# A change to a kernel

A Trainium2 kernel in Tile for eight cores. Each change is traced through the code before it is run; then its result is given, and at the end why.

## The reference

~~~python
import jax, jax.numpy as jnp
from jax import lax
import numpy as np
D_MODEL = 1024
BATCH = 1
SEQ = 1024
DEPTH = 1
CHUNK = 64
CONV_WIDTH = D_MODEL
CONV_GROUPS = 16
CONV_K = 3
LRU_WIDTH = D_MODEL
LRU_HEADS = 16
LRU_HEAD_DIM = LRU_WIDTH // LRU_HEADS
LRU_CONV_K = 4
LRU_C = 8.0
D_FF = ((-(-8 * D_MODEL // 3)) + 255) // 256 * 256
RMS_EPS = 1e-6
IN_WIDTHS = (CONV_WIDTH, CONV_WIDTH, CONV_WIDTH, LRU_WIDTH, LRU_WIDTH, D_MODEL, D_MODEL)
IN_TOTAL = sum(IN_WIDTHS)
SPLIT_POINTS = tuple(int(v) for v in np.cumsum(IN_WIDTHS)[:-1])
kernel_name = "hybrid_shortconv_rglru_gated_merge"
def rmsnorm(x, g):
    xf = x.astype(jnp.float32)
    var = jnp.mean(xf * xf, axis=-1, keepdims=True)
    return (xf * lax.rsqrt(var + RMS_EPS) * g.astype(jnp.float32)).astype(x.dtype)
def causal_depthwise_conv(x, w, b=None):
    K = w.shape[0]
    S = x.shape[1]
    xp = jnp.pad(x, ((0, 0), (K - 1, 0), (0, 0)))
    y = xp[:, 0:S] * w[0]
    for k in range(1, K):
        y = y + xp[:, k:k + S] * w[k]
    if b is not None:
        y = y + b
    return y
def rg_lru(x, w_a, b_a, w_x, b_x, lam):
    Bsz, S, W = x.shape
    f32 = jnp.float32
    xf = x.astype(f32)
    xh = xf.reshape(Bsz, S, LRU_HEADS, LRU_HEAD_DIM)
    r = jax.nn.sigmoid(jnp.einsum('bshd,hde->bshe', xh, w_a.astype(f32)).reshape(Bsz, S, W) + b_a.astype(f32))
    i = jax.nn.sigmoid(jnp.einsum('bshd,hde->bshe', xh, w_x.astype(f32)).reshape(Bsz, S, W) + b_x.astype(f32))
    log_a = -LRU_C * r * jax.nn.softplus(-lam.astype(f32))
    a = jnp.exp(log_a)
    b = jnp.sqrt(-jnp.expm1(2.0 * log_a)) * (i * xf)
    n_chunks = S // CHUNK
    a_c = a.reshape(Bsz, n_chunks, CHUNK, W)
    b_c = b.reshape(Bsz, n_chunks, CHUNK, W)
    def combine(left, right):
        a_l, b_l = left
        a_r, b_r = right
        return a_l * a_r, a_r * b_l + b_r
    a_cum, h_loc = lax.associative_scan(combine, (a_c, b_c), axis=2)
    def step(h_prev, inp):
        a_cum_k, h_loc_k = inp
        h = h_loc_k + a_cum_k * h_prev[:, None, :]
        return h[:, -1], h
    h0 = jnp.zeros((Bsz, W), f32)
    _, hs = lax.scan(step, h0, (jnp.moveaxis(a_cum, 1, 0), jnp.moveaxis(h_loc, 1, 0)))
    return jnp.moveaxis(hs, 0, 1).reshape(Bsz, S, W).astype(x.dtype)
def setup_float32(seed: int = 0) -> dict:
    key = jax.random.key(0)
    ks = jax.random.split(key, 24)
    f32 = jnp.float32
    nrm = lambda k, shape, fan_in: jax.random.normal(k, shape, f32) * (fan_in ** -0.5)
    x = jax.random.normal(ks[0], (BATCH, SEQ, D_MODEL), f32)
    ln1_g = 1.0 + 0.02 * jax.random.normal(ks[1], (DEPTH, D_MODEL), f32)
    w_in = nrm(ks[2], (DEPTH, D_MODEL, IN_TOTAL), D_MODEL)
    conv_a_w = nrm(ks[3], (DEPTH, CONV_K, CONV_WIDTH), CONV_K)
    conv_b_w = nrm(ks[4], (DEPTH, LRU_CONV_K, LRU_WIDTH), LRU_CONV_K)
    conv_b_b = 0.02 * jax.random.normal(ks[5], (DEPTH, LRU_WIDTH), f32)
    lru_wa = nrm(ks[6], (DEPTH, LRU_HEADS, LRU_HEAD_DIM, LRU_HEAD_DIM), LRU_HEAD_DIM)
    lru_ba = 0.02 * jax.random.normal(ks[7], (DEPTH, LRU_WIDTH), f32)
    lru_wx = nrm(ks[8], (DEPTH, LRU_HEADS, LRU_HEAD_DIM, LRU_HEAD_DIM), LRU_HEAD_DIM)
    lru_bx = 0.02 * jax.random.normal(ks[9], (DEPTH, LRU_WIDTH), f32)
    u = jax.random.uniform(ks[10], (DEPTH, LRU_WIDTH), f32, 0.9, 0.999)
    s = u ** (1.0 / LRU_C)
    lru_lambda = jnp.log(s) - jnp.log1p(-s)
    w_out_a = nrm(ks[11], (DEPTH, CONV_WIDTH, D_MODEL), CONV_WIDTH)
    w_out_b = nrm(ks[12], (DEPTH, LRU_WIDTH, D_MODEL), LRU_WIDTH)
    gate_bias = 0.02 * jax.random.normal(ks[13], (DEPTH, 2, D_MODEL), f32)
    w_o = nrm(ks[14], (DEPTH, D_MODEL, D_MODEL), D_MODEL)
    ln2_g = 1.0 + 0.02 * jax.random.normal(ks[15], (DEPTH, D_MODEL), f32)
    w_ffn_gate = nrm(ks[16], (DEPTH, D_MODEL, D_FF), D_MODEL)
    w_ffn_up = nrm(ks[17], (DEPTH, D_MODEL, D_FF), D_MODEL)
    w_ffn_down = nrm(ks[18], (DEPTH, D_FF, D_MODEL), D_FF)
    final_g = 1.0 + 0.02 * jax.random.normal(ks[19], (D_MODEL,), f32)
    return {"x": x, "ln1_g": ln1_g, "w_in": w_in, "conv_a_w": conv_a_w,
            "conv_b_w": conv_b_w, "conv_b_b": conv_b_b, "lru_wa": lru_wa,
            "lru_ba": lru_ba, "lru_wx": lru_wx, "lru_bx": lru_bx,
            "lru_lambda": lru_lambda, "w_out_a": w_out_a, "w_out_b": w_out_b,
            "gate_bias": gate_bias, "w_o": w_o, "ln2_g": ln2_g,
            "w_ffn_gate": w_ffn_gate, "w_ffn_up": w_ffn_up,
            "w_ffn_down": w_ffn_down, "final_g": final_g}
def reference_float32(x, ln1_g, w_in, conv_a_w, conv_b_w, conv_b_b, lru_wa, lru_ba,
              lru_wx, lru_bx, lru_lambda, w_out_a, w_out_b, gate_bias, w_o,
              ln2_g, w_ffn_gate, w_ffn_up, w_ffn_down, final_g):
    for l in range(DEPTH):
        h = rmsnorm(x, ln1_g[l])
        proj = h @ w_in[l]
        b_a, c_a, x_a, x_b, g_b, gate_a_logit, gate_b_logit = jnp.split(proj, SPLIT_POINTS, axis=-1)
        y_a = b_a * causal_depthwise_conv(c_a * x_a, conv_a_w[l])
        u_b = causal_depthwise_conv(x_b, conv_b_w[l], conv_b_b[l])
        y_b = rg_lru(u_b, lru_wa[l], lru_ba[l], lru_wx[l], lru_bx[l], lru_lambda[l])
        y_b = y_b * jax.nn.gelu(g_b)
        merged = (jax.nn.sigmoid(gate_a_logit + gate_bias[l, 0]) * (y_a @ w_out_a[l])
                  + jax.nn.sigmoid(gate_b_logit + gate_bias[l, 1]) * (y_b @ w_out_b[l]))
        x = x + merged @ w_o[l]
        h = rmsnorm(x, ln2_g[l])
        x = x + (jax.nn.silu(h @ w_ffn_gate[l]) * (h @ w_ffn_up[l])) @ w_ffn_down[l]
    return rmsnorm(x, final_g)
_drawn_inputs = setup_float32
def setup_float32(seed=0):
    import zlib
    import numpy as np
    out = dict(_drawn_inputs(seed))
    spreads = {}
    factors = {'ln1_g': 2.743,
     'lru_ba': 59.662,
     'lru_bx': 54.703,
     'gate_bias': 8.0,
     'ln2_g': 12.072,
     'final_g': 8.047,
     'conv_b_b': 4.791}
    for name, (base, spread) in spreads.items():
        noise = np.random.default_rng([zlib.crc32(name.encode()), seed]).standard_normal(out[name].shape)
        drawn = base * np.exp(spread * noise) if base else spread * noise
        out[name] = __import__('jax').numpy.asarray(drawn.astype(out[name].dtype))
    for name, factor in factors.items():
        out[name] = (out[name] * factor).astype(out[name].dtype)
    return out
def setup_inputs():
    return {k: jnp.asarray(v).astype(jnp.bfloat16) for k, v in setup_float32(0).items()}
def reference(**inputs):
    out = reference_float32(**{k: v.astype(jnp.float32) for k, v in inputs.items()})
    return jax.tree.map(lambda v: v.astype(jnp.bfloat16), out)
~~~

## The kernel

This version passes the check below.

~~~python
from concourse import bass, mybir
from concourse.libnrt import (
    PhysicalAddress,
    get_dma_mask_from_physical,
    logical_to_physical_core_id,
)
from concourse.kernels.custom_comms.operand import DstId, remote_transfer
from concourse.masks import make_identity
BF = mybir.dt.bfloat16
F32 = mybir.dt.float32
ACTF = mybir.ActivationFunctionType
ALU = mybir.AluOpType
D = 1024
S = 1024
P = 128
KB = 8
DFF2 = 1408
JB = 11
EPS = 1e-6
MESH = ("core_b", "hbm")
def input_shard_spec():
    return {
        "x": (None, "core_a", None),
        "conv_a_w": (None, None, MESH),
        "conv_b_w": (None, None, MESH),
        "conv_b_b": (None, MESH),
        "lru_wa": (None, MESH, None, None),
        "lru_ba": (None, MESH),
        "lru_wx": (None, MESH, None, None),
        "lru_bx": (None, MESH),
        "lru_lambda": (None, MESH),
        "gate_bias": (None, None, MESH),
        "w_ffn_gate": (None, None, "hbm"),
        "w_ffn_up": (None, None, "hbm"),
        "w_ffn_down": (None, "hbm", None),
    }
def _phys(arm, r):
    base = arm.logical - arm.logical % 8
    return logical_to_physical_core_id(base + r, arm.node_id_4, trn_type="TRN2")
def _split(mask, n, taken=0):
    free = [e for e in range(16) if (mask & ~taken) >> e & 1][:n]
    assert len(free) == n
    return sum(1 << e for e in free)
def kernel(tc, ins, outs):
    nc = tc.nc
    out = outs[0]
    V, A, G, T, SY = nc.vector, nc.scalar, nc.gpsimd, nc.tensor, nc.sync
    x = ins["x"][0]
    w_in = ins["w_in"][0]
    E = mybir.EngineType
    from contextlib import ExitStack
    with ExitStack() as es:
        pp = es.enter_context(tc.sbuf_pool(name="persist", bufs=1))
        ps = es.enter_context(tc.psum_pool(name="ps", bufs=8))
        def bank(dtype=F32, shape=None):
            return ps.tile(shape or [P, 512], dtype, tag="bank", name="bank")
        rxb = pp.tile([P, 2, 4], BF, name="rxb")
        rta = pp.tile([P, 2, 4], BF, name="rta")
        rhl = pp.tile([P, 2], F32, name="rhl")
        txb = pp.tile([P, 2, 4], BF, name="txb")
        tta = pp.tile([P, 2, 4], BF, name="tta")
        thl = pp.tile([P, 2], F32, name="thl")
        rya = pp.tile([P, 8, P], BF, name="rya")
        ryb = pp.tile([P, 8, 2, P], BF, name="ryb")
        rg = pp.tile([P, 8, P], BF, name="rg")
        rh = pp.tile([P, 640], F32, name="rh")
        rp = pp.tile([P, D], BF, name="rp")
        fin = pp.tile([P, 8, D], BF, name="fin")
        yas = pp.tile([P, 4, 2, P], BF, name="yas")
        ybs = pp.tile([P, 4, 2, 2, P], BF, name="ybs")
        gsend = pp.tile([P, 4, 2, P], BF, name="gsend")
        hsend = pp.tile([P, 640], F32, name="hsend")
        g2h = pp.tile([P, 8], F32, name="g2h")
        ident = pp.tile([P, P], BF, name="ident")
        ones = pp.tile([P, P], BF, name="ones")
        prow = pp.tile([64, P], BF, name="prow")
        prow1 = pp.tile([8, P], BF, name="prow1")
        ln1c = pp.tile([P, 8], BF, name="ln1c")
        par = pp.tile([P, 64], F32, name="par")
        mhalf = pp.tile([P, 4], F32, name="mhalf")
        xo = pp.tile([P, D], BF, name="xo")
        woa = pp.tile([P, KB, D], BF, name="woa")
        wob = pp.tile([P, KB, D], BF, name="wob")
        wo = pp.tile([P, KB, D], BF, name="wo")
        wg = pp.tile([P, KB, DFF2], BF, name="wg")
        cc = es.enter_context(
            tc.collective(
                replica_groups=[list(range(8))],
                shared_outs=[rxb[:], rta[:], rhl[:], rya[:], ryb[:], rg[:], rh[:], rp[:], fin[:]],
                sems=16,
            )
        )
        sya, syb, sg, sh, spp = cc.sems[:5]
        sfin = cc.sems[5:13]
        sxb, sta, shl = cc.sems[13:16]
        es.enter_context(
            tc.manual_schedule(engines={E.PE, E.Activation, E.DVE, E.Pool, E.SP})
        )
        p1 = es.enter_context(ExitStack())
        q = p1.enter_context(tc.sbuf_pool(name="ph1", bufs=1))
        q2 = p1.enter_context(tc.sbuf_pool(name="ph1b", bufs=2))
        qx = p1.enter_context(tc.sbuf_pool(name="phx", bufs=4))
        V.memset(prow[:], 0.0)
        make_identity(nc, ident[:])
        V.memset(ones[:], 1.0)
        wz = q.tile([P, 512], BF, name="wz")
        V.memset(wz[:], 0.0)
        V.memset(mhalf[:], -0.5)
        wst = q.tile([P, 2, 2, P], BF, name="wst")
        V.memset(wst[:], 0.0)
        xbp = q.tile([P, 2, 516], BF, name="xbp")
        tap = q.tile([P, 2, 516], BF, name="tap")
        for t in (xbp, tap):
            V.memset(t[:, :, 0:4], 0.0)
        cst = q.tile([P, 8, 2], F32, name="cst")
        dmy = q.tile([P, 8], F32, name="dmy")
        flag = q.tile([P, 1], F32, name="flag")
        V.memset(dmy[:], 1.0)
        at = {}
        xt = {}
        TS = (3, 0, 1, 2)
        for n, t in enumerate(TS):
            xt[t] = qx.tile([P, D], BF, name="xr", tag="xr")
            SY.dma_start(out=xt[t][:], in_=x[t * P : (t + 1) * P, :])
            if n == 0:
                SY.dma_start(out=prow1[:], in_=ins["ln1_g"][0].rearrange("(k c) -> k c", c=P))
        win = [q.tile([P, KB, 2 * P], BF, name=f"win{g}") for g in (3, 1, 2, 0, 4, 5, 6)]
        w4 = w_in.rearrange("(k p) c -> p k c", p=P)
        XB, CA, XA, BA, GB, GTA, GTB = 3, 1, 2, 0, 4, 5, 6
        win = [win[(XB, CA, XA, BA, GB, GTA, GTB).index(g)] for g in range(7)]
        pid = nc.partition_id(engines=[E.SP, E.Activation])
        big = [
            A.dma_start(
                out=win[XB][:, k : k + 4], in_=w4[:, k : k + 4, bass.ds(pid % 4 * (2 * P) + XB * D, 2 * P)]
            )
            for k in (0, 4)
        ]
        grp = pid % 4
        def params(items, eng=G):
            for nm, ap, n in items:
                r0 = at.setdefault("n", 0)
                eng.dma_start(out=prow[r0 : r0 + n, :], in_=ap.rearrange("i (b c) -> (i b) c", c=P))
                at[nm] = r0
                at["n"] = r0 + n
        params(
            (
                ("gb", ins["conv_b_w"][0], 8),
                ("bb", ins["conv_b_b"][:, :], 2),
                ("ga", ins["conv_a_w"][0], 6),
                ("lam", ins["lru_lambda"][:, :], 2),
                ("ba", ins["lru_ba"][:, :], 2),
                ("bx", ins["lru_bx"][:, :], 2),
            ),
        )
        def pcol(nm, b, i=0):
            j = at[nm] + 2 * i + b
            return par[:, j : j + 1]
        xT = q.tile([P, 4, KB, P], BF, name="xT")
        xw = q.tile([P, 4, KB, P], BF, name="xw")
        def load(o, i, depth=4):
            d = SY.dma_start(out=o, in_=i)
            if len(big) >= depth:
                tc.add_manual_dep(
                    d.ins,
                    big[-depth].ins.name,
                    mybir.DependencyInfo(mybir.DependencyClass.Sync, mybir.DependencyReason.DATA),
                    reason="keep the rings short",
                )
            big.append(d)
        def load_w(g):
            for k in range(0, KB, 4):
                load(win[g][:, k : k + 4], w4[:, k : k + 4, bass.ds(grp * (2 * P) + g * D, 2 * P)])
        def chunks(w, nm, step):
            src = ins[nm][0].rearrange("(k p) c -> p k c", p=P)
            n = src.shape[1]
            for k in range(0, n, step):
                e = min(n, k + step)
                load(w[:, k:e], src[:, k:e])
        def cols(w, nm, j, depth):
            src = ins[nm][0].rearrange("(k p) c -> p k c", p=P)
            c = slice(j * P, min(j + 4, JB) * P)
            for k in range(0, KB, 2):
                load(w[:, k : k + 2, c], src[:, k : k + 2, c], depth)
        load_w(CA)
        load_w(XA)
        for i, nm in enumerate(("lru_wa", "lru_wx")):
            wv = ins[nm][0].rearrange("(b h) k c -> h k b c", h=2)
            for h in range(2):
                c = slice(h * 64, h * 64 + 64)
                SY.dma_start(out=wst[c, i, :, c], in_=wv[h])
        params((("gbias", ins["gate_bias"][0], 4), ("ln2", ins["ln2_g"][:, :], 8)), SY)
        for g in (BA, GB, GTA, GTB):
            load_w(g)
        SY.dma_start(out=xo[:], in_=x[bass.ds(grp * P, P), :])
        chunks(woa, "w_out_a", 1)
        chunks(wob, "w_out_b", 1)
        chunks(wo, "w_o", 1)
        cols(wg, "w_ffn_gate", 0, 2)
        ss = q.tile([P, 8], F32, name="ss")
        rs = q.tile([P, 8], F32, name="rs")
        xwv = xw[:].rearrange("p t k r -> p (t k r)").bitcast(F32).rearrange("p (a b c) -> p a b c", a=2, b=2)
        hseq, cpr = xwv[:, 0], xwv[:, 1]
        hin = q.tile([P, 2], F32, name="hin")
        warm = bank()
        for _ in range(4):
            T.matmul(warm[:], ones[:], wz[:], start=True, stop=True)
        pt = bank(BF, [P, 8])
        T.transpose(pt[:], prow1[:], ident[:8, :8])
        V.tensor_copy(ln1c[:], pt[:])
        def pair(src, dst, sem, bit=1):
            for arm in tc.SwitchCoreId([E.Pool], n=512):
                me = arm.logical % 8
                pa = PhysicalAddress.from_phys(_phys(arm, me ^ bit))
                cc.remote_dma_fused(
                    [
                        remote_transfer(
                            dst_ids=[DstId(rid=pa.rid, pnc=pa.pnc)],
                            dma_engine_mask=0xFFFF if bit == 1 else _split(
                                get_dma_mask_from_physical(arm.pa.phys, _phys(arm, me ^ bit)), 8
                            ),
                            remote_sem=sem.sem,
                            src=src,
                            dst=dst,
                        )
                    ]
                )
        def sumsq(t):
            junk = q.tile([P, D], BF, name="junk", tag="junk")
            A.activation(junk[:], xt[t][:], ACTF.Square, accum_out=ss[:, t : t + 1])
        rhi = q.tile([P, 4], BF, name="rhi")
        rlo = q.tile([P, 4], BF, name="rlo")
        rsb = q.tile([P, 512], F32, name="rsb")
        rsb2 = q.tile([P, 512], F32, name="rsb2")
        def root_ss(c):
            G.tensor_scalar(rs[:, c], ss[:, c], 1.0 / D, EPS, ALU.mult, ALU.add)
            G.tensor_tensor(rs[:, c], rs[:, c], mhalf[:, c], ALU.pow)
            G.tensor_copy(rhi[:, c], rs[:, c])
            G.tensor_tensor(rlo[:, c], rs[:, c], rhi[:, c], ALU.subtract)
        def spread(b, ts):
            for t in ts:
                for i, r in enumerate((rhi, rlo)):
                    T.matmul(
                        b[:, t * P : (t + 1) * P],
                        r[:, t : t + 1].to_broadcast([P, P]),
                        ident[:],
                        start=(i == 0),
                        stop=(i == 1),
                    )
        def scaled(eng, t):
            eng.tensor_tensor(
                xT[:, t], xw[:, t], rsb[:, t * P : (t + 1) * P].unsqueeze(1).to_broadcast([P, KB, P]), ALU.mult
            )
        def trans(src, k0):
            pz = bank(BF, [P, 4, P])
            for k in range(4):
                T.transpose(pz[:, k], src[:, (k0 + k) * P : (k0 + k + 1) * P], ident[:])
            return pz
        def evac(t, pz, k0):
            V.tensor_tensor(
                xw[:, t, k0 : k0 + 4], pz[:], ln1c[:, k0 : k0 + 4].unsqueeze(2).to_broadcast([P, 4, P]), ALU.mult
            )
        def proj_c(g, i, b, c, src=None, ks=range(KB), first=True):
            bv = b[:].rearrange("p (c r) -> p c r", r=P)
            for k in ks:
                T.matmul(
                    bv[:, c],
                    win[g][:, k, i * P : i * P + P],
                    (src or xT)[:, c, k, :],
                    start=(k == 0 and first),
                    stop=(k == KB - 1),
                    skip_group_check=(len(ks) < KB),
                )
        def proj(g, i, src=None):
            b = bank()
            proj_c(g, i, b, slice(0, 4), src)
            return b
        st = [{}, {}]
        r4 = lambda ap: ap.rearrange("p (d r) -> p d r", r=P)
        def halo(t, r):
            V.tensor_scalar(t[:, :, 0:4], r[:], flag[:, 0:1], None, ALU.mult)
        def conv_b(h, c):
            if c.stop == 512:
                st[h]["u"] = q2.tile([P, 512], F32, name="u", tag="u")
                st[h]["ub"] = q2.tile([P, 512], BF, name="ub")
            u, ub = st[h]["u"], st[h]["ub"]
            for k in range(4):
                src = xbp[:, h, 1 + k + c.start : 1 + k + c.stop]
                if k == 0:
                    V.tensor_scalar(u[:, c], src, pcol("gb", h), pcol("bb", h), ALU.mult, ALU.add)
                else:
                    V.scalar_tensor_tensor(
                        (ub if k == 3 else u)[:, c], src, pcol("gb", h, k), u[:, c], ALU.mult, ALU.add
                    )
        def c_a(h):
            st[h]["cab"] = proj(CA, h, xw)
        def c_a2(h):
            ca = st[h]["ca"] = q2.tile([P, 512], F32, name="ca", tag="ca")
            V.tensor_tensor(ca[:], st[h]["cab"][:], rsb2[:], ALU.mult)
        def x_a(h):
            st[h]["xa"] = proj(XA, h, xw)
        def x_a2(h):
            V.tensor_tensor(tap[:, h, 4:516], st[h]["xa"][:], st[h]["ca"][:], ALU.mult)
        def gates_mm(h):
            z = st[h]["z"] = [bank(), bank()]
            for i in range(2):
                T.matmul(z[i][:], wst[:, i, h], st[h]["ub"][:], start=True, stop=True)
        def lru_act(h):
            zr, zi = st[h]["z"]
            tr = q2.tile([P, 512], F32, name="tr", tag="u")
            ti = q2.tile([P, 512], BF, name="ti")
            av = st[h]["av"] = qx.tile([P, 512], F32, name="av", tag="xr")
            tv = st[h]["tv"] = q2.tile([P, 512], BF, name="tv")
            c = lambda i: cst[:, i, h : h + 1]
            A.activation(tr[:], zr[:], ACTF.Tanh, bias=c(3), scale=0.5)
            A.activation(ti[:], zi[:], ACTF.Tanh, bias=c(4), scale=0.5)
            A.activation(tv[:], tr[:], ACTF.Tanh, bias=c(2), scale=c(2))
            A.activation(av[:], tr[:], ACTF.Exp, bias=c(1), scale=c(1))
            A.activation(tr[:], av[:], ACTF.Square)
            st[h]["sq"], st[h]["ti"] = tr, ti
        def lru_iu(h):
            ti = st[h]["ti"]
            iu = st[h]["iu"] = q2.tile([P, 512], BF, name="iu")
            G.tensor_scalar(ti[:], ti[:], 1.0, None, ALU.add)
            G.tensor_tensor(iu[:], ti[:], st[h]["ub"][:], ALU.mult)
        def lru_tv(h):
            V.scalar_tensor_tensor(st[h]["tv"][:], st[h]["sq"][:], 1.0, st[h]["tv"][:], ALU.add, ALU.mult)
        def root(h):
            A.activation(st[h]["tv"][:], st[h]["tv"][:], ACTF.Sqrt, scale=0.25)
        def conv_a(h):
            cv = q2.tile([P, 512], F32, name="cv", tag="ca")
            cvb = st[h]["cvb"] = q2.tile([P, 512], BF, name="cvb")
            src = lambda k: tap[:, h, 2 + k : 514 + k]
            V.tensor_scalar(cv[:], src(0), pcol("ga", h, 0), None, ALU.mult)
            V.scalar_tensor_tensor(cv[:], src(1), pcol("ga", h, 1), cv[:], ALU.mult, ALU.add)
            V.scalar_tensor_tensor(cvb[:], src(2), pcol("ga", h, 2), cv[:], ALU.mult, ALU.add)
        def b_a(h):
            st[h]["ba"] = proj(BA, h)
        def y_a(h):
            V.tensor_tensor(yas[:, :, h], r4(st[h]["cvb"][:]), r4(st[h]["ba"][:]), ALU.mult)
        def g_b(h):
            st[h]["gb"] = proj(GB, h)
        def gelu(h):
            glb = st[h]["glb"] = q2.tile([P, 512], BF, name="glb")
            A.activation(glb[:], st[h]["gb"][:], ACTF.Gelu_apprx_tanh)
        def lru_in(h):
            V.tensor_tensor(st[h]["iu"][:], st[h]["iu"][:], st[h]["tv"][:], ALU.mult)
        def scan(h):
            V.tensor_tensor_scan(hseq[:, h], st[h]["av"][:], st[h]["iu"][:], 0.0, ALU.mult, ALU.add)
        def cumprod(h):
            V.tensor_tensor_scan(cpr[:, h], st[h]["av"][:], wz[:], 1.0, ALU.mult, ALU.add)
        def y_b(h):
            V.scalar_tensor_tensor(cpr[:, h], cpr[:, h], hin[:, h : h + 1], hseq[:, h], ALU.mult, ALU.add)
            V.tensor_tensor(ybs[:, :, h, 0], r4(cpr[:, h]), r4(st[h]["glb"][:]), ALU.mult)
        def gate(i, h):
            b = proj((GTA, GTB)[i], h)
            A.activation(gsend[:, :, h] if i else ybs[:, :, h, 1], r4(b[:]), ACTF.Tanh, bias=cst[:, 5 + i, h : h + 1], scale=0.5)
        def a2a(src, dst, sem):
            for arm in tc.SwitchCoreId([E.Pool], n=512):
                me = arm.logical % 8
                ph = arm.pa.phys
                dests = range(me // 4 * 4, me // 4 * 4 + 4)
                masks = {d: get_dma_mask_from_physical(ph, _phys(arm, d)) for d in dests}
                trs, taken = [], 0
                for d in sorted(dests, key=lambda d: (bin(masks[d]).count("1"), d)):
                    em = _split(masks[d], 4, taken)
                    taken |= em
                    pa = PhysicalAddress.from_phys(_phys(arm, d))
                    trs.append(
                        remote_transfer(
                            dst_ids=[DstId(rid=pa.rid, pnc=pa.pnc)],
                            dma_engine_mask=em,
                            remote_sem=sem.sem,
                            src=src(d % 4),
                            dst=dst(slice(me % 4 * 2, me % 4 * 2 + 2)),
                        )
                    )
                cc.remote_dma_fused(trs)
        full = slice(0, 512)
        f = lambda ap: ap[:].rearrange("p b r -> p (b r)")
        def tile_in(t):
            pz = [trans(xt[t], k0) for k0 in (0, 4)]
            for i in range(2):
                evac(t, pz[i], 4 * i)
            sumsq(t)
        for arm in tc.SwitchCoreId([E.Pool], n=512):
            G.memset(flag[:], float(arm.logical % 8 // 4))
        rsp = bank()
        xb = [bank(), bank()]
        def xb_mm(t, ks):
            for i in range(2):
                proj_c(XB, i, xb[i], slice(t, t + 1), xw, ks, t != 0)
        def rs_of(ts):
            c = slice(ts[0] * P, (ts[-1] + 1) * P)
            spread(rsp, ts)
            A.activation(rsb[:, c], rsp[:, c], ACTF.Copy)
        tile_in(3)
        tile_in(0)
        root_ss(slice(3, 4))
        lo, hi = range(4), range(4, KB)
        xb_mm(3, lo)
        tile_in(1)
        xb_mm(0, lo)
        xb_mm(3, hi)
        xb_mm(0, hi)
        tile_in(2)
        rs_of([3])
        root_ss(slice(0, 3))
        xb_mm(1, lo)
        xb_mm(1, hi)
        for i in range(2):
            V.tensor_tensor(txb[:, i], xb[i][:, 508:512], rsb[:, 508:512], ALU.mult)
        pair(f(txb), f(rxb), sxb, 4)
        cc.wait_inc(sxb, 8, acquire=[rxb[:]])
        ca0 = st[0]["cab"] = bank()
        proj_c(CA, 0, ca0, slice(3, 4), xw)
        xb_mm(2, range(KB))
        spread(rsp, [0, 1, 2])
        A.activation(rsb[:, :384], rsp[:, :384], ACTF.Copy)
        A.activation(rsb2[:], rsp[:], ACTF.Square)
        proj_c(CA, 0, ca0, slice(0, 2), xw)
        pt = bank(BF, [P, 64])
        T.transpose(pt[:], prow[:], ident[:64, :64])
        proj_c(CA, 0, ca0, slice(2, 3), xw)
        for t in range(4):
            scaled(G, t)
        for i in range(2):
            V.tensor_tensor(xbp[:, i, 4:516], xb[i][:], rsb[:], ALU.mult)
        V.tensor_copy(par[:], pt[:])
        halo(xbp, rxb)
        A.activation(cst[:, 0, :], par[:, at["lam"] : at["lam"] + 2], ACTF.Softplus, scale=-1.0)
        A.activation(dmy[:], dmy[:], ACTF.Tanh)
        conv_b(0, full)
        c_a2(0)
        V.tensor_scalar(cst[:, 3], par[:, at["ba"] : at["ba"] + 2], 0.5, None, ALU.mult)
        V.tensor_scalar(cst[:, 4], par[:, at["bx"] : at["bx"] + 2], 0.5, None, ALU.mult)
        V.tensor_scalar(cst[:, 1], cst[:, 0], -4.0, None, ALU.mult)
        V.tensor_scalar(cst[:, 2], cst[:, 0], 4.0, None, ALU.mult)
        c_a(1)
        x_a(0)
        gates_mm(0)
        lru_act(0)
        lru_iu(0)
        conv_b(1, full)
        x_a(1)
        ba0 = st[0]["ba"] = bank()
        proj_c(BA, 0, ba0, slice(0, 3), ks=range(2))
        gates_mm(1)
        c_a2(1)
        x_a2(0)
        x_a2(1)
        V.tensor_copy(tta[:], tap[:, :, 512:516])
        pair(f(tta), f(rta), sta, 4)
        cc.wait_inc(sta, 8, acquire=[rta[:]])
        lru_act(1)
        lru_iu(1)
        proj_c(BA, 0, ba0, slice(0, 3), ks=range(2, KB))
        proj_c(BA, 0, ba0, slice(3, 4))
        lru_tv(0)
        cumprod(0)
        b_a(1)
        halo(tap, rta)
        conv_a(0)
        V.tensor_scalar(
            cst[:, 5:7],
            par[:, at["gbias"] : at["gbias"] + 4].rearrange("p (i b) -> p i b", b=2),
            0.5,
            None,
            ALU.mult,
        )
        V.tensor_copy(g2h[:], par[:, at["ln2"] : at["ln2"] + 8])
        lru_tv(1)
        root(0)
        root(1)
        cumprod(1)
        lru_in(0)
        scan(0)
        lru_in(1)
        scan(1)
        V.tensor_copy(thl[:], hseq[:, :, 511])
        pair(thl[:], rhl[:], shl, 4)
        cc.wait_inc(shl, 8, acquire=[rhl[:]])
        conv_a(1)
        y_a(0)
        y_a(1)
        a2a(lambda d: f(yas[:, d]), lambda m: f(rya[:, m]), sya)
        g_b(0)
        gelu(0)
        g_b(1)
        gelu(1)
        V.tensor_scalar(hin[:], rhl[:], flag[:, 0:1], None, ALU.mult)
        y_b(0)
        y_b(1)
        gate(0, 0)
        gate(0, 1)
        f3 = lambda ap: ap.rearrange("p b i r -> p (b i r)")
        a2a(lambda d: f3(ybs[:, d]), lambda m: f3(ryb[:, m]), syb)
        gate(1, 0)
        gate(1, 1)
        cc.wait_inc(sya, 16, acquire=[rya[:]])
        cc.wait_inc(syb, 16, acquire=[ryb[:]])
        a2a(lambda d: f(gsend[:, d]), lambda m: f(rg[:, m]), sg)
        cc.wait_inc(sg, 16, acquire=[rg[:]])
        p1.close()
        z = es.enter_context(tc.sbuf_pool(name="ph2", bufs=1, reuse_waits="tile"))
        z2 = es.enter_context(tc.sbuf_pool(name="ph2b", bufs=2, reuse_waits="tile"))
        wu = z.tile([P, KB, DFF2], BF, name="wu")
        wd = z.tile([P, JB, D], BF, name="wd")
        gf = z.tile([P, D], BF, name="gf")
        cols(wu, "w_ffn_up", 0, 3)
        for j in (4, 8):
            cols(wg, "w_ffn_gate", j, 3 if j == 4 else 4)
            cols(wu, "w_ffn_up", j, 4)
        chunks(wd, "w_ffn_down", 1)
        SY.dma_start(out=gf[:], in_=ins["final_g"][:].partition_broadcast(P))
        mg = z.tile([P, KB, P], BF, name="mg")
        pab = {}
        def out_proj(i, mh):
            b = pab[i, mh] = bank()
            w, y = ((woa, rya[:]), (wob, ryb[:, :, 0]))[i]
            for m in range(4):
                mm = mh * 4 + m
                for k in range(KB):
                    T.matmul(
                        b[:, m * P : (m + 1) * P],
                        w[:, k, mm * P : (mm + 1) * P],
                        y[:, k],
                        start=(k == 0),
                        stop=(k == KB - 1),
                    )
        def merge(mh):
            ms = slice(mh * 4, mh * 4 + 4)
            t1 = z2.tile([P, 4, P], BF, name="t1")
            t2 = z2.tile([P, 4, P], BF, name="t2")
            for i, tt in enumerate((t1, t2)):
                V.scalar_tensor_tensor(
                    tt[:],
                    rg[:, ms] if i else ryb[:, ms, 1],
                    1.0,
                    pab[i, mh][:].rearrange("p (m r) -> p m r", r=P),
                    ALU.add,
                    ALU.mult,
                )
            V.tensor_tensor(mg[:, ms], t1[:], t2[:], ALU.add)
        out_proj(0, 0)
        out_proj(0, 1)
        out_proj(1, 0)
        merge(0)
        out_proj(1, 1)
        merge(1)
        x1 = z.tile([P, D], BF, name="x1")
        hs_v = hsend[:, :512].bitcast(BF).rearrange("p (k r) -> p k r", r=P)
        rs_own = hsend[:, 512:640]
        jk = z.tile([P, D], BF, name="jk")
        s2 = z.tile([P, 8], F32, name="s2")
        s2b = z.tile([P, 2], BF, name="s2b")
        wb = [bank(), bank()]
        tb = {}
        bv = bank()
        def w_o_mm(n, ks):
            for k in ks:
                T.matmul(
                    wb[n][:], mg[:, k], wo[:, k, n * 512 : n * 512 + 512], start=(k == 0), stop=(k == KB - 1)
                )
        cut4 = ((0, 1), (1, 2), (2, 4))
        def x1_add(n, i):
            a, e = cut4[i]
            o = slice(n * 512 + a * P, n * 512 + e * P)
            V.scalar_tensor_tensor(x1[:, o], wb[n][:, a * P : e * P], 0.5, xo[:, o], ALU.mult, ALU.add)
        def x1_tr(n, i):
            a, e = cut4[i]
            t = tb[n, i] = bank(BF, [P, 2, P])
            for m in range(a, e):
                mm = n * 4 + m
                T.transpose(t[:, m - a], x1[:, mm * P : (mm + 1) * P], ident[:])
        def x1_out(n, i):
            a, e = cut4[i]
            ms = slice(n * 4 + a, n * 4 + e)
            g2 = g2h[:, ms].unsqueeze(2).to_broadcast([P, e - a, P])
            V.tensor_tensor(hs_v[:, ms], tb[n, i][:, : e - a], g2, ALU.mult)
        def x1_sq(n):
            ns = slice(n * 512, n * 512 + 512)
            A.activation(jk[:, ns], x1[:, ns], ACTF.Square, accum_out=s2[:, n : n + 1])
        w_o_mm(0, range(4))
        w_o_mm(1, range(4))
        w_o_mm(0, range(4, 8))
        for i in range(3):
            x1_add(0, i)
        x1_sq(0)
        w_o_mm(1, (4, 5))
        x1_tr(0, 0)
        w_o_mm(1, (6,))
        x1_tr(0, 1)
        w_o_mm(1, (7,))
        x1_tr(0, 2)
        for i in range(3):
            x1_out(0, i)
        for i in range(3):
            x1_add(1, i)
        x1_sq(1)
        dmy2 = z.tile([P, 4], F32, name="dmy2")
        def second_half():
            for i in range(3):
                x1_tr(1, i)
            for i in range(3):
                x1_out(1, i)
        def ffn_rstd():
            for i in range(2):
                T.matmul(
                    bv[:, :P], s2b[:, i : i + 1].to_broadcast([P, P]), ident[:], start=(i == 0), stop=(i == 1)
                )
            V.tensor_copy(rs_own, bv[:, :P])
            pair(hsend[:], rh[:], sh)
            cc.wait_inc(sh, 16, acquire=[rh[:]])
        G.tensor_tensor(s2[:, 2:3], s2[:, 0:1], s2[:, 1:2], ALU.add)
        G.tensor_scalar(s2[:, 2:3], s2[:, 2:3], 1.0 / D, EPS, ALU.mult, ALU.add)
        G.tensor_tensor(s2[:, 3:4], s2[:, 2:3], mhalf[:, :1], ALU.pow)
        G.tensor_copy(s2b[:, 0:1], s2[:, 3:4])
        G.tensor_tensor(s2b[:, 1:2], s2[:, 3:4], s2b[:, 0:1], ALU.subtract)
        def gate_up(hT, nm):
            hv = hT[:, :512].bitcast(BF).rearrange("p (k r) -> p k r", r=P)
            rsv = hT[:, 512:640]
            hid = z.tile([P, JB, P], BF, name=f"hid{nm}")
            for j0 in range(0, JB, 4):
                n = min(4, JB - j0)
                bg, bu = bank(), bank()
                def part(b, w, ks, first=False):
                    for j in range(n):
                        for k in ks:
                            T.matmul(
                                b[:, j * P : (j + 1) * P],
                                w[:, k, (j0 + j) * P : (j0 + j + 1) * P],
                                hv[:, k],
                                start=(j == 0 and k == 0) if first else (k == 0),
                                stop=(k == KB - 1),
                                skip_group_check=first,
                            )
                if j0 == 0 and nm == "own":
                    part(bg, wg, (0,), True)
                    part(bg, wg, (1,), True)
                    part(bg, wg, (2, 3), True)
                    part(bu, wu, (0, 1), True)
                    second_half()
                    part(bu, wu, (2, 3), True)
                    part(bg, wg, (4, 5), True)
                    part(bg, wg, (6, 7), True)
                    ffn_rstd()
                    part(bu, wu, range(4, 8), True)
                else:
                    part(bg, wg, range(KB))
                    part(bu, wu, range(KB))
                rb = rsv.unsqueeze(1).to_broadcast([P, n, P])
                gg = z2.tile([P, 4, P], F32, name="gg")
                gs = z2.tile([P, 4, P], BF, name="gs")
                uu = z2.tile([P, 4, P], BF, name="uu")
                v3 = lambda b: b[:, : n * P].rearrange("p (j r) -> p j r", r=P)
                V.tensor_tensor(gg[:, :n], v3(bg), rb, ALU.mult)
                A.activation(gs[:, :n], gg[:, :n], ACTF.Silu)
                V.tensor_tensor(uu[:, :n], v3(bu), rb, ALU.mult)
                V.tensor_tensor(hid[:, j0 : j0 + n], gs[:, :n], uu[:, :n], ALU.mult)
            return hid
        def down(hid, n, b, last):
            for k in range(JB):
                T.matmul(
                    b[:], hid[:, k], wd[:, k, n * 512 : n * 512 + 512], start=(k == 0), stop=(k == JB - 1 and not last)
                )
        hid_own = gate_up(hsend, "own")
        hid_peer = gate_up(rh, "peer")
        A.activation(dmy2[:], mhalf[:], ACTF.Sqrt, scale=-1.0)
        psend = z.tile([P, D], BF, name="psend")
        bs = [bank(), bank()]
        down(hid_peer, 0, bs[0], False)
        V.tensor_copy(psend[:, :512], bs[0][:])
        down(hid_peer, 1, bs[1], False)
        V.tensor_copy(psend[:, 512:], bs[1][:])
        pair(psend[:], rp[:], spp)
        cc.wait_inc(spp, 16, acquire=[rp[:]])
        cuts = (0, 512, 832, 1024)
        fs = z.tile([P, 8], F32, name="fs")
        xg = z.tile([P, 832], F32, name="xg")
        xs = z.tile([P, 832], BF, name="xs")
        rpx = z.tile([P, 192], BF, name="rpx")
        fsend = z.tile([P, D], BF, name="fsend")
        G.tensor_tensor(xg[:, :512], rp[:, :512], x1[:, :512], ALU.add)
        G.tensor_tensor(xg[:, 512:], rp[:, 512:832], x1[:, 512:832], ALU.add)
        V.tensor_tensor(rpx[:], rp[:, 832:], x1[:, 832:], ALU.add)
        for n in range(3):
            c0, c1 = cuts[n], cuts[n + 1]
            ns = slice(c0, c1)
            b = bank()
            bv_ = b[:, : c1 - c0]
            for k in range(JB):
                T.matmul(bv_, hid_own[:, k], wd[:, k, ns], start=(k == 0), stop=(n < 2 and k == JB - 1))
            if n < 2:
                V.tensor_tensor(xg[:, ns], bv_, xg[:, ns], ALU.add)
                A.activation(jk[:, ns], xg[:, ns], ACTF.Square, scale=D**-0.5, accum_out=fs[:, n : n + 1])
            else:
                T.matmul(bv_, ident[:], rpx[:], start=False, stop=True)
                A.activation(jk[:, ns], bv_, ACTF.Square, scale=D**-0.5, accum_out=fs[:, n : n + 1])
            if n < 2:
                V.tensor_tensor(xs[:, ns], xg[:, ns], gf[:, ns], ALU.mult)
            if n == 1:
                V.scalar_tensor_tensor(fs[:, 5:6], fs[:, 1:2], EPS, fs[:, 0:1], ALU.add, ALU.add)
        A.activation(fs[:, 3:4], fs[:, 2:3], ACTF.Sqrt, bias=fs[:, 5:6])
        V.reciprocal(fs[:, 3:4], fs[:, 3:4])
        V.scalar_tensor_tensor(fsend[:, 832:], bv_, fs[:, 3:4], gf[:, 832:], ALU.mult, ALU.mult)
        A.activation(fsend[:, 512:832], xs[:, 512:], ACTF.Copy, scale=fs[:, 3:4])
        V.tensor_scalar(fsend[:, :512], xs[:, :512], fs[:, 3:4], None, ALU.mult)
        ov = out[0].rearrange("(r p) c -> p r c", p=P)
        for arm in tc.SwitchCoreId([E.Pool], n=512):
            me = arm.logical % 8
            p0 = _phys(arm, 0)
            m = get_dma_mask_from_physical(arm.pa.phys, p0)
            if m == 0xFFFF:
                m = 0xFFFF if me < 2 else 0x00FF
            pa = PhysicalAddress.from_phys(p0)
            if me == 0:
                for r in range(1, 8):
                    cc.wait_inc(sfin[r], 16 if r == 1 else 8, acquire=[fin[:, r]])
                continue
            cc.remote_dma_fused(
                [
                    remote_transfer(
                        dst_ids=[DstId(rid=pa.rid, pnc=pa.pnc)],
                        dma_engine_mask=m,
                        remote_sem=sfin[me].sem,
                        src=fsend[:],
                        dst=fin[:, me],
                    )
                ]
            )
        with tc.If(pid == 0):
            SY.dma_start(out=ov[:, 0], in_=fsend[:])
            for r in (1, 2, 4, 6):
                SY.dma_start(out=ov[:, r], in_=fin[:, r])
            for r in (5, 3, 7):
                A.dma_start(out=ov[:, r], in_=fin[:, r])
~~~

## The check

Each version is built for the chip and then run in the instruction-level simulator with its race detector on. The run must end, and the outputs must be finite and agree with the reference within bounds. A version can fail by a data race, a semaphore race, a deadlock, NaN or inf, wrong values, a read of memory that it has not written, or a refusal by the build. The simulator fills memory that was never written with NaN and refuses most reads of bytes that still belong to an earlier tile. Tile gives a tile its slot at its first write; tiles of one tag take their slots in the order in which the code first writes them, while other ready work may be reordered; a deadlock over slots is found when the kernel is built.

## Change 1, to the kernel above

~~~diff
--- before.py
+++ after.py
@@ -65,7 +65,7 @@
         rg = pp.tile([P, 8, P], BF, name="rg")
         rh = pp.tile([P, 640], F32, name="rh")
         rp = pp.tile([P, D], BF, name="rp")
-        fin = pp.tile([P, 8, D], BF, name="fin")
+        fin = pp.tile([P, 8, D + 4], BF, name="fin")
         yas = pp.tile([P, 4, 2, P], BF, name="yas")
         ybs = pp.tile([P, 4, 2, 2, P], BF, name="ybs")
         gsend = pp.tile([P, 4, 2, P], BF, name="gsend")
@@ -128,7 +128,7 @@
         w4 = w_in.rearrange("(k p) c -> p k c", p=P)
         XB, CA, XA, BA, GB, GTA, GTB = 3, 1, 2, 0, 4, 5, 6
         win = [win[(XB, CA, XA, BA, GB, GTA, GTB).index(g)] for g in range(7)]
-        pid = nc.partition_id(engines=[E.SP, E.Activation])
+        pid = nc.partition_id(engines=[E.SP, E.Activation, E.DVE])
         big = [
             A.dma_start(
                 out=win[XB][:, k : k + 4], in_=w4[:, k : k + 4, bass.ds(pid % 4 * (2 * P) + XB * D, 2 * P)]
@@ -675,11 +675,36 @@
         pair(psend[:], rp[:], spp)
         cc.wait_inc(spp, 16, acquire=[rp[:]])
         cuts = (0, 512, 832, 1024)
-        fs = z.tile([P, 8], F32, name="fs")
+        fs = z.tile([P, 16], F32, name="fs")
         xg = z.tile([P, 832], F32, name="xg")
-        xs = z.tile([P, 832], BF, name="xs")
+        xs = z.tile([P, D + 4], BF, name="xs")
+        xsum = xs[:, D:].bitcast(F32)
         rpx = z.tile([P, 192], BF, name="rpx")
         fsend = z.tile([P, D], BF, name="fsend")
+        def collect(c):
+            for arm in tc.SwitchCoreId([E.Pool], n=512):
+                me = arm.logical % 8
+                p0 = _phys(arm, 0)
+                m = get_dma_mask_from_physical(arm.pa.phys, p0)
+                if m == 0xFFFF:
+                    m = 0xFFFF if me < 2 else 0x00FF
+                pa = PhysicalAddress.from_phys(p0)
+                if me == 0:
+                    if c.start:
+                        for r in range(1, 8):
+                            cc.wait_inc(sfin[r], 32 if r == 1 else 16, acquire=[fin[:, r]])
+                    continue
+                cc.remote_dma_fused(
+                    [
+                        remote_transfer(
+                            dst_ids=[DstId(rid=pa.rid, pnc=pa.pnc)],
+                            dma_engine_mask=m,
+                            remote_sem=sfin[me].sem,
+                            src=xs[:, c],
+                            dst=fin[:, me, c],
+                        )
+                    ]
+                )
         G.tensor_tensor(xg[:, :512], rp[:, :512], x1[:, :512], ALU.add)
         G.tensor_tensor(xg[:, 512:], rp[:, 512:832], x1[:, 512:832], ALU.add)
         V.tensor_tensor(rpx[:], rp[:, 832:], x1[:, 832:], ALU.add)
@@ -693,44 +718,23 @@
             if n < 2:
                 V.tensor_tensor(xg[:, ns], bv_, xg[:, ns], ALU.add)
                 A.activation(jk[:, ns], xg[:, ns], ACTF.Square, scale=D**-0.5, accum_out=fs[:, n : n + 1])
+                V.tensor_tensor(xs[:, ns], xg[:, ns], gf[:, ns], ALU.mult)
             else:
                 T.matmul(bv_, ident[:], rpx[:], start=False, stop=True)
-                A.activation(jk[:, ns], bv_, ACTF.Square, scale=D**-0.5, accum_out=fs[:, n : n + 1])
-            if n < 2:
-                V.tensor_tensor(xs[:, ns], xg[:, ns], gf[:, ns], ALU.mult)
+                A.activation(jk[:, ns], bv_, ACTF.Square, scale=D**-0.5, accum_out=xsum[:, 0:1])
+                V.tensor_tensor(xs[:, ns], bv_, gf[:, ns], ALU.mult)
+            if n == 0:
+                collect(slice(0, 512))
             if n == 1:
-                V.scalar_tensor_tensor(fs[:, 5:6], fs[:, 1:2], EPS, fs[:, 0:1], ALU.add, ALU.add)
-        A.activation(fs[:, 3:4], fs[:, 2:3], ACTF.Sqrt, bias=fs[:, 5:6])
-        V.reciprocal(fs[:, 3:4], fs[:, 3:4])
-        V.scalar_tensor_tensor(fsend[:, 832:], bv_, fs[:, 3:4], gf[:, 832:], ALU.mult, ALU.mult)
-        A.activation(fsend[:, 512:832], xs[:, 512:], ACTF.Copy, scale=fs[:, 3:4])
-        V.tensor_scalar(fsend[:, :512], xs[:, :512], fs[:, 3:4], None, ALU.mult)
+                V.scalar_tensor_tensor(xsum[:, 1:2], fs[:, 1:2], EPS, fs[:, 0:1], ALU.add, ALU.add)
+        collect(slice(512, D + 4))
         ov = out[0].rearrange("(r p) c -> p r c", p=P)
-        for arm in tc.SwitchCoreId([E.Pool], n=512):
-            me = arm.logical % 8
-            p0 = _phys(arm, 0)
-            m = get_dma_mask_from_physical(arm.pa.phys, p0)
-            if m == 0xFFFF:
-                m = 0xFFFF if me < 2 else 0x00FF
-            pa = PhysicalAddress.from_phys(p0)
-            if me == 0:
-                for r in range(1, 8):
-                    cc.wait_inc(sfin[r], 16 if r == 1 else 8, acquire=[fin[:, r]])
-                continue
-            cc.remote_dma_fused(
-                [
-                    remote_transfer(
-                        dst_ids=[DstId(rid=pa.rid, pnc=pa.pnc)],
-                        dma_engine_mask=m,
-                        remote_sem=sfin[me].sem,
-                        src=fsend[:],
-                        dst=fin[:, me],
-                    )
-                ]
-            )
         with tc.If(pid == 0):
-            SY.dma_start(out=ov[:, 0], in_=fsend[:])
-            for r in (1, 2, 4, 6):
-                SY.dma_start(out=ov[:, r], in_=fin[:, r])
-            for r in (5, 3, 7):
-                A.dma_start(out=ov[:, r], in_=fin[:, r])
+            for r in (0, 1, 2, 4, 5, 3, 6, 7):
+                src, dst = (fin[:, r, :D], fin[:, r, :D]) if r else (xs[:, :D], fsend[:])
+                sums = fin[:, r, D:].bitcast(F32) if r else xsum
+                rr = fs[:, 8 + r : 9 + r]
+                A.activation(rr, sums[:, 0:1], ACTF.Sqrt, bias=sums[:, 1:2])
+                V.reciprocal(rr, rr)
+                V.tensor_scalar(dst, src, rr, None, ALU.mult)
+                SY.dma_start(out=ov[:, r], in_=dst)
~~~

### Trace

1. Hunks in order.
 - `fin` grows from `[P, 8, D]` to `[P, 8, D + 4]` BF in pool `persist`.
 - `nc.partition_id` also loads the DVE.
 - `fs` goes from 8 to 16 F32 columns, and `xs` from 832 to D + 4 BF columns. `xsum` is an F32 view of the last four BF columns of `xs`.
 - A function `collect(c)` sends `xs[:, c]` to core 0's `fin[:, me, c]` on `sfin[me]`. Core 0 waits for 32 or 16 in the call where `c.start` is nonzero.
 - The n loop writes `xs` for all three cuts, puts the last square sum in `xsum[:, 0:1]` and the rest in `xsum[:, 1:2]`, and calls `collect(slice(0, 512))` at n == 0 and `collect(slice(512, D + 4))` after the loop.
 - The per-core root, reciprocal and scaling go, and so does the old send.
 - Under `tc.If(pid == 0)` each of eight rows gets Sqrt, reciprocal, scaling and a DMA on SP.

2. Space. `fin` adds 8·4·2 = 64 bytes. `xs` goes from 1664 to 2056 bytes and `fs` from 32 to 64. The persistent tiles total about 115 KB and phase 2 about 81 KB, while phase 1 with `win` (28672), `xT`/`xw` (16384), `qx` (8192) and `ph1b` (about 20 KB) is about 86 KB. The worst sum is near 201,500 bytes against about 212,800 usable, so roughly 11 KB stay free.

3. Views. `xs[:, D:]` starts at byte 2048 and holds 8 bytes, giving two F32 columns. `fin[:, r, D:]` starts at r·2056 + 2048: 2048 for r = 0, 8272 for r = 3, 16440 for r = 7. All are multiples of 4, and the Trainium skill's SBUF page asks only for a start at a multiple of the element size. The innermost run is four contiguous BF elements, so the view as two F32 is well formed.

4. Who writes `xs` before each send? At n = 0, `V.tensor_tensor(xs[:, ns], xg[:, ns], gf[:, ns], ALU.mult)` writes 0..512, and the first send reads exactly 0..512. At n = 1 the DVE writes 512..832, then `xsum[:, 1:2]` from `fs[:, 1:2]` and `fs[:, 0:1]`, both accumulated by ACT at n = 0 and 1. At n = 2 ACT writes `xsum[:, 0:1]` and DVE writes 832..1024. Columns 1024..1028 are therefore both sums, and the second send reads 512..1028 only after all writes in the code. Nothing in the send is unwritten.

5. Can the first send still be reading when later writes land in the same tile? The send covers columns 0..512; later writes cover 512..1028. They share no byte. On core 0 no send is issued, and `xs` is afterwards only read, with the result going to `fsend`.

6. Semaphore counts. For me = 1, a mask of `0xFFFF` has 16 engines, so one send gives 16 and two give 32. For me = 4 the former wait of 8 shows eight engines per send; two give 16. For me = 7 likewise 16. The wait is `cc.wait_inc(sfin[r], 32 if r == 1 else 16, acquire=[fin[:, r]])`, once per r. Could two transfers on one semaphore let the wait pass early? The Trainium skill's DMA page warns of that when the wait is for part of the combined count, because a later transfer's early completions fill it. Here the wait is for the whole sum of both, and only those two ever increment `sfin[r]`. Each engine contributes its two increments, each landing after its own data. The hazard does not apply.

7. Core 0's arm in the first call: `c.start` is 0, so the arm issues nothing and continues. The wait comes in the second call, where `c.start` is 512. The seven waits need sends that no peer makes dependent on core 0 at that point. Each peer's first send follows its own n = 0 work and its second follows n = 2. No cycle forms. Whether a switch arm without instructions is accepted by the builder is not visible in the printed lines.

8. Pool order: the added switch at n == 0 follows the three G/V additions that produced `xg` and `rpx`, and Pool has nothing more to do in the loop, so DVE, ACT and PE work for n = 1 and 2 does not stand behind it.

9. PSUM at n = 2. ACT squares `bv_` and DVE multiplies `bv_` by `gf[:, 832:]`, both reading the bank that the PE wrote. That is a two-engine access to one bank, which raises an error on the chip if simultaneous. Bass's tile layer tracks such same-bank pairs and serializes them, and the PE's last matmul into the bank has `stop=True`. The DVE has one PSUM input, as allowed.

10. The conditional on core 0. Registers for `pid` exist on SP, Activation and now DVE, and the body uses exactly those: `A.activation`, `V.reciprocal`, `V.tensor_scalar`, `SY.dma_start`. Trip r = 0: `rr = fs[:, 8:9]`, source `xs[:, :D]`, destination `fsend[:]`, sums `xsum`. Trip r = 5: `fs[:, 13:14]`, `fin[:, 5, :D]` in place. Last trip r = 7: `fs[:, 15:16]`, the final column of 16. All bounds hold.

11. Does the DVE overwrite `fin[:, r, :D]` before both halves have arrived? `acquire=[fin[:, r]]` takes the whole row of 1028 columns after the full count, and ACT's and DVE's accesses depend on it. The in-place scaling has identical input and output patterns, so no partial overlap arises. The output DMA reads after the DVE write through a tracked dependency. On r = 0, `fsend` is written before its DMA; other cores neither write nor read it.

12. Values. Sqrt computes sqrt(s2 + (s0 + s1 + EPS)) with each s already divided by D through `scale=D**-0.5`. The n = 2 sum includes the peer part through `T.matmul(bv_, ident[:], rpx[:], start=False, stop=True)`. The reciprocal then multiplies x·gf held in BF, which adds one BF rounding in columns 832..1024 and matches what 0..832 already had. Row r uses its own sender's sums, since each sender's tail travels with its row. Rows r of `ov` and slots of `fin` keep the same index.

13. Weighing. The riskiest new access is the DVE's in-place write of `fin[:, r, :D]` while two remote transfers fill that row; the wait for the full 32 or 16 with `acquire=[fin[:, r]]` closes it. Left over are a switch arm with no instructions on core 0 and `fsend` first written inside the conditional, neither shown to be refused. The forecast is that the version passes.

Verdict before the run: it passes the check (chance of passing: 82 in 100).

### Result

The version produced NaN or inf.

~~~text
concourse.bass_interp.WorkerFailure: Worker process crashed during simulation: 5 (exit code 1), 6 (exit code 1)
Worker 5 raised bass_rust.NonfiniteError: xs_5947 has 2 nan elements, 0.0030281007751937986%
(The other workers' errors are in this exception's `raised`, and on stderr.)
~~~

## Trying a fix

Worker 5's `xs_5947` has 2 NaN elements, 0.0030281% of 66048 = 128·516: exactly the source of `collect(slice(512, D + 4))`. Every column there is written. But columns 1024..1028 hold two F32 sums, placed by `xsum = xs[:, D:].bitcast(F32)`, and `src=xs[:, c]` reads them as four BF numbers. A finite F32's low half is arbitrary mantissa bits; as BF it is NaN or inf once its eight exponent bits are all ones, about one in 256, over 256 such halves. Worker 6 likely met the same. The transfer must read the tail as F32. BF pairs read as F32 are safe, since the upper BF supplies the exponent, as `hsend` and `rh` already do. Hence F32 tiles at both ends, `fin` included, with BF views for the columns.

~~~diff
--- before.py
+++ after.py
@@ -66,5 +66,5 @@
         rh = pp.tile([P, 640], F32, name="rh")
         rp = pp.tile([P, D], BF, name="rp")
-        fin = pp.tile([P, 8, D + 4], BF, name="fin")
+        fin = pp.tile([P, 8, D // 2 + 2], F32, name="fin")
         yas = pp.tile([P, 4, 2, P], BF, name="yas")
         ybs = pp.tile([P, 4, 2, 2, P], BF, name="ybs")
@@ -678,6 +678,7 @@
         fs = z.tile([P, 16], F32, name="fs")
         xg = z.tile([P, 832], F32, name="xg")
-        xs = z.tile([P, D + 4], BF, name="xs")
-        xsum = xs[:, D:].bitcast(F32)
+        xst = z.tile([P, D // 2 + 2], F32, name="xst")
+        xs = xst[:, : D // 2].bitcast(BF)
+        xsum = xst[:, D // 2 :]
         rpx = z.tile([P, 192], BF, name="rpx")
         fsend = z.tile([P, D], BF, name="fsend")
@@ -701,5 +702,5 @@
                             dma_engine_mask=m,
                             remote_sem=sfin[me].sem,
-                            src=xs[:, c],
+                            src=xst[:, c],
                             dst=fin[:, me, c],
                         )
@@ -725,13 +726,14 @@
                 V.tensor_tensor(xs[:, ns], bv_, gf[:, ns], ALU.mult)
             if n == 0:
-                collect(slice(0, 512))
+                collect(slice(0, D // 4))
             if n == 1:
                 V.scalar_tensor_tensor(xsum[:, 1:2], fs[:, 1:2], EPS, fs[:, 0:1], ALU.add, ALU.add)
-        collect(slice(512, D + 4))
+        collect(slice(D // 4, D // 2 + 2))
         ov = out[0].rearrange("(r p) c -> p r c", p=P)
         with tc.If(pid == 0):
             for r in (0, 1, 2, 4, 5, 3, 6, 7):
-                src, dst = (fin[:, r, :D], fin[:, r, :D]) if r else (xs[:, :D], fsend[:])
-                sums = fin[:, r, D:].bitcast(F32) if r else xsum
+                row = fin[:, r, : D // 2].bitcast(BF)
+                src, dst = (row, row) if r else (xs, fsend[:])
+                sums = fin[:, r, D // 2 :] if r else xsum
                 rr = fs[:, 8 + r : 9 + r]
                 A.activation(rr, sums[:, 0:1], ACTF.Sqrt, bias=sums[:, 1:2])
~~~

Both transfers now read F32 words: sums as themselves, and BF pairs whose upper member is finite. Sizes stay 2056 bytes per row, the cut at F32 column 256 is BF column 512, and the counts 32 and 16 are unchanged. The new risk is the BF view of one `fin` row, written in place; `hsend` and `rh` show the same kind of view. A fault in the final conditional could still be hidden. A pass is likely. Chance of passing: 85 in 100.

The patched version passed the check.

The pass confirms that the patched program is accepted when both the send and `fin` use F32. No hunk was tested alone, and the patched version was not run on a chip. The same bytes travel, so the patch quiets the check and cures no wrong value. It gives up nothing: both sends and the counts 32 and 16 stay. "The transfer must read the tail as F32" is too strong: a BF high and low split, as in `rhi` and `rlo`, is another way.

## Why change 1 failed

The deciding rule, read from the message's element count and borne out by the patched version, is that the checker tests elements in the dtype of the view through which they are read, not in the type in which they were written. Before the change the sums stayed in `fs`, an F32 tile read only as F32, and the final send carried `fsend`, whose columns are all true BF values.

On a chip nothing objects: source and destination are both BF, so the code's send is a copy without a cast.

The trace in hindsight. Step 3 stopped short: "the view as two F32 is well formed" is true, but the step checked only that the F32 views of both tiles are legal. It also miscounted one offset: for r = 3, 3·2056 + 2048 is 8216, not 8272, and still a multiple of 4. Step 4 then asked only whether the sent bytes had been written: "Nothing in the send is unwritten". Neither asked under which dtype the send reads columns 1024 to 1027. That question, together with the check's listing of NaN or inf as a failure, would have shown the risk. Step 13 was therefore wrong to rank the in-place write of `fin[:, r, :D]` as the riskiest new access and to forecast a pass; the second send was the access that failed.

The printed kernel also offered a contrast: `hsend` mixes BF data with fp32 values, but it is an F32 tile, its BF part is the bitcast view `hs_v`, and `pair(hsend[:], rh[:], sh)` sends it as F32.

Step 7 does not say what core 0's waits hold. `cc.wait_inc` there only declares a count, for which later accesses to `fin[:, r]` wait. Its conclusion of no cycle stands.

To carry over. When a change packs fp32 values into a BF tile and sends the bytes that hold them, check the dtype under which the send reads them: a finite fp32's low half can be a BF NaN or inf to the simulator, whereas finite BF pairs viewed as fp32 can be neither.
